# A change to a kernel

A Trainium2 kernel in raw Bass. Each change is traced through the code before it is run; then its result is given, and at the end why.

## The inputs

From the reference program:

~~~python
D_MODEL = 1024
BATCH = 1
SEQ = 128
DEPTH = 2
DEC_BATCH = 1
DEC_SEQ = 512
PAST_LEN = 128
GRID_W = 64
ROPE_THETA = 10000.0
Q_BLOCK = 128
EPS = 1e-6
D_MIX = D_MODEL
GROUP_W = D_MIX // 4
RW_HEADS = 4
RW_HEAD_DIM = GROUP_W // RW_HEADS
RW_DECAY_RANK = 64
RW_ICLR_RANK = 32
RW_GATE_RANK = 128
RW_DECAY_SCALE = 0.6065306597
MLA_HEADS = 4
MLA_NOPE_DIM = 64
MLA_ROPE_DIM = 32
MLA_V_DIM = GROUP_W // MLA_HEADS
MLA_QK_DIM = MLA_NOPE_DIM + MLA_ROPE_DIM
MLA_Q_RANK = 192
MLA_KV_RANK = 128
GQA_HEADS = 4
GQA_KV_HEADS = 2
GQA_HEAD_DIM = GROUP_W // GQA_HEADS
GQA_GROUP = GQA_HEADS // GQA_KV_HEADS
CONV_W = 3
IN_SPLITS = (
    GROUP_W, GROUP_W, GROUP_W,
    RW_DECAY_RANK, RW_DECAY_RANK,
    RW_ICLR_RANK, RW_ICLR_RANK,
    RW_GATE_RANK,
    MLA_Q_RANK, MLA_KV_RANK, MLA_ROPE_DIM,
    GQA_HEADS * GQA_HEAD_DIM, GQA_KV_HEADS * GQA_HEAD_DIM, GQA_KV_HEADS * GQA_HEAD_DIM,
    GROUP_W, GROUP_W, GROUP_W,
)
D_IN = 2720
PEER_HEADS = 8
PEER_N_KEYS = 128
~~~

The reference program's inputs, by name, type and shape:

~~~text
x_prompt: float32 [1, 128, 1024]
x_sample: float32 [1, 512, 1024]
state_rwkv: float32 [1, 2, 2, 4, 64, 64]
cache_mla_ckv: float32 [1, 2, 128, 128]
cache_mla_krope: float32 [1, 2, 128, 32]
cache_gqa_k: float32 [1, 2, 128, 2, 64]
cache_gqa_v: float32 [1, 2, 128, 2, 64]
c: float32 [1, 1024]
c_ctx: float32 [1024]
norm1_g: float32 [2, 1024]
norm2_g: float32 [2, 1024]
w_mod: float32 [2, 1024, 6144]
b_mod: float32 [2, 6144]
w_in: float32 [2, 1024, 2720]
w_out: float32 [2, 1024, 1024]
rw_w0: float32 [2, 2, 256]
rw_wu: float32 [2, 2, 64, 256]
rw_a0: float32 [2, 2, 256]
rw_au: float32 [2, 2, 32, 256]
rw_gu: float32 [2, 128, 256]
rw_kk: float32 [2, 256]
rw_ka: float32 [2, 256]
rw_rk: float32 [2, 4, 64]
rw_gn: float32 [2, 256]
mla_qa_g: float32 [2, 192]
mla_wuq: float32 [2, 192, 384]
mla_kva_g: float32 [2, 128]
mla_wukv: float32 [2, 128, 512]
mla_qn_g: float32 [2, 96]
mla_kn_g: float32 [2, 96]
gqa_qn_g: float32 [2, 64]
gqa_kn_g: float32 [2, 64]
conv_w: float32 [2, 3, 256]
conv_b: float32 [2, 256]
peer_wq: float32 [2, 1024, 2048]
peer_k1: float32 [2, 8, 128, 128]
peer_k2: float32 [2, 8, 128, 128]
peer_u: float32 [2, 16384, 1024]
peer_v: float32 [2, 16384, 1024]
~~~

## The kernel

This version passes the check below. Parts that the changes do not touch are left out, as marked.

~~~python
from contextlib import ExitStack, contextmanager
import numpy as np
import concourse.bass as bass
from concourse import mybir
F32 = mybir.dt.float32
U32 = mybir.dt.uint32
ALU = mybir.AluOpType
ACT = mybir.ActivationFunctionType
AX = mybir.AxisListType
P = 128
DEPTH, D, SEQ, DEC, PAST = 2, 1024, 128, 512, 128
TILES = (SEQ + DEC) // P
TOK = TILES * P
KC = D // P
EPS = 1e-6
GW = 256
HD = 64
D_IN = 2720
# ... lines 19 to 24 left out
FIRST_STAGE_SEMAPHORE = 160
# ... lines 26 to 51 left out
    before = [s < t, s > t]
# ... lines 53 to 66 left out
    row, col = (pos // 64).astype(np.float32), (pos % 64).astype(np.float32)
    parts = []
# ... lines 69 to 75 left out
class Marks:
    def __init__(self, sem, *names):
        self.sem, self.names, self.made = sem, names, 0
    def __call__(self, name, step=0):
        return self.sem, step * len(self.names) + self.names.index(name) + 1
    def one(self, name, step=0):
        self.made += 1
        assert self(name, step)[1] == self.made, (name, step, self.made)
        return 1
class Order:
    def __init__(self, eng, sem, base=0):
        self.eng, self.sem, self.base, self.n = eng, sem, base, 0
    def __call__(self, ins):
        self.mark(ins)
        self.after(0)
    def mark(self, ins):
        ins.then_inc(self.sem, 1)
        self.n += 1
    def after(self, lag):
        if self.n - lag > 0 or not isinstance(self.base, int) or self.base > 0:
            self.eng.wait_ge(self.sem, self.base + self.n - lag)
@contextmanager
def stage(nc):
    with ExitStack() as ctx:
        made = []
        def sem(name):
            made.append(ctx.enter_context(nc.semaphore(name, num=FIRST_STAGE_SEMAPHORE + len(made))))
            return made[-1]
# ... lines 104 to 107 left out
class Memory:
    def __init__(self):
        self.inp, self.out = {}, {}
def at_layer(ap, l):
    x = ap[bass.ds(l, 1)]
    names = "abcd"[:len(ap.shape) - 1]
    left = " ".join(names)
    right = f"(l {names[0]}) " + " ".join(names[1:])
    return x.rearrange(f"l {left} -> {right}")
def row(m, name, a=0, n=None):
    s, full = ROW[name]
    return m.rows[:, s + a:s + a + (full if n is None else n)]
def const(m, name, a=0, n=None, parts=P):
    s, full = CONST[name]
    return m.const[0:parts, s + a:s + a + (full if n is None else n)]
# ... lines 123 to 240 stand in the diff
        squares = Marks(sem("squares_summed"), "tile")
# ... lines 242 to 248 stand in the diff
        blocks = [(n, t, min(512, D_IN - n * 512)) for n in range(NB) for t in tiles]
        last_of = [max(i for i, b in enumerate(blocks) if b[0] == n) for n in range(NB)]
        def output(i):
            n, k, cols = blocks[i]
            return m.z[:, k, n * 512:n * 512 + cols]
        with nc.Block() as block:
            @block.sync
            def _(eng):
                src = at_layer(m.inp["w_in"], l).rearrange("(c p) n -> p c n", p=P)
                for n in range(NB):
                    cols = min(512, D_IN - n * 512)
                    if n >= 2:
                        eng.wait_ge(*made("block", last_of[n - 2]))
                    eng.dma_start(m.w[n % 2][:, :, 0:cols], src[:, :, n * 512:n * 512 + cols]).then_inc(w_loaded[n % 2], 16)
                    if n == 1:
                        eng.dma_start(m.rows[:, :], m.inp["rows"][l].partition_broadcast(P)).then_inc(rows_loaded, 16)
                        eng.dma_start(m.const[:, P:], m.inp["const"][:, P:]).then_inc(rows_loaded, 16)
                eng.wait_ge(rows_loaded, 32)
            @block.scalar
            def _(eng):
# ... lines 269 to 280 stand in the diff
                        kept[1].sem, kept[1].one("block", i // 2))
            @block.gpsimd
            def _(eng):
                eng.wait_ge(mean_ready, 1)
                eng.tensor_tensor(m.small[:, 16 + T0:16 + TILES], m.small[:, 8 + T0:8 + TILES], m.neg_half[:, T0:TILES],
                                  ALU.pow).then_inc(rstd_ready, 1)
            @block.vector
            def _(eng):
                eng.wait_ge(*squares("tile", len(tiles) - 1))
                eng.tensor_scalar(m.small[:, 8 + T0:8 + TILES], m.small[:, T0:TILES], EPS, None, ALU.add).then_inc(mean_ready, 1)
                eng.wait_ge(rstd_ready, 1)
                for t in tiles:
                    eng.tensor_scalar(XS[:, t, :], m.x[:, t, :], m.small[:, 16 + t:17 + t], None,
                                      ALU.mult).then_inc(scaled.sem, scaled.one("tile", t - T0))
                for c in range(KC):
                    eng.wait_ge(*turned("chunk", c))
                    eng.tensor_scalar(m.hT[:, c, LAT], m.ps[:, 2 * (c % 2), 0:LAT.stop - LAT.start],
                                      m.mod_col[l][:, 1, 1, c:c + 1], m.mod_col[l][:, 0, 1, c:c + 1],
                                      ALU.mult, ALU.add).then_inc(h_lat.sem, h_lat.one("chunk", c))
                for i in range(0, len(blocks), 2):
                    eng.wait_ge(*made("block", i))
                    eng.tensor_copy(output(i), m.ps[:, 4 + i % 4, 0:blocks[i][2]]).then_inc(
                        kept[0].sem, kept[0].one("block", i // 2))
            @block.tensor
            def _(eng):
                eng.wait_ge(*scaled("tile", len(tiles) - 1))
# ... lines 307 to 323 stand in the diff
                    if i >= 4:
                        eng.wait_ge(*kept[i % 2]("block", (i - 4) // 2))
                    for c in range(KC):
                        mm = eng.matmul(m.ps[:, 4 + i % 4, 0:cols], m.hT[:, c, k * P:(k + 1) * P],
                                        m.w[n % 2][:, c, 0:cols], start=(c == 0), stop=(c == KC - 1))
                    mm.then_inc(made.sem, made.one("block", i))
def stage_rwkv(nc, m, l):
    STEPS = TILES
    LANES = range(2)
# ... lines 333 to 343 left out
    with stage(nc) as sem:
        loaded, zeroed = sem("rwkv_weights_loaded"), sem("state_zeroed")
# ... lines 346 to 351 left out
        squares = [Marks(sem(f"squares{d}"), "sum") for d in LANES]
        ordered, act_ordered = sem("rwkv_order"), sem("rwkv_scalar_order")
        ident = const(m, "ident")
# ... lines 355 to 358 left out
        with nc.Block() as block:
            @block.sync
            def _(eng):
# ... lines 362 to 561 left out
            def _(eng):
                o = Order(eng, ordered)
                def prepare(part, d, n):
# ... lines 565 to 571 left out
                        eng.tensor_scalar(m.kn[d][:, 0:4], m.kn[d][:, 0:4], EPS, None, ALU.add).then_inc(squares[d].sem, squares[d].one("sum", n))
# ... lines 573 to 578 left out
                        eng.tensor_scalar(m.sg[d][:, :], m.sg[d][:, :], 0.5, 0.5, ALU.mult, ALU.add).then_inc(vec[d].sem, vec[d].one("gates", n))
# ... lines 580 to 613 left out
                    else:
# ... lines 615 to 621 left out
                        for q in range(2):
                            ins = eng.tensor_scalar(m.state_in[d][:, q, :], m.state[d][:, q, :], m.ends[d][:, 2 * q:2 * q + 1],
# ... lines 624 to 633 left out
                def keep(d, n):
                    eng.wait_ge(*pe[d]("end", n))
                    eng.tensor_copy(m.o[:, tile_of(n, d), d * GW:(d + 1) * GW], bank(d, 2)[:, 0:GW]).then_inc(vec[d].sem, vec[d].one("y_kept", n))
                    for q in range(2):
                        ins = eng.scalar_tensor_tensor(m.state[d][:, q, :], bank(d, 3)[:, q * P:(q + 1) * P],
# ... lines 639 to 655 left out
def rope(o, eng, x, half, cos, sin, tmp):
# ... lines 657 to 664 left out
    o(eng.tensor_tensor(x1, x1, t1, ALU.subtract))
# ... lines 666 to 672 stand in the diff
        mean1, norm1, rows1 = Marks(sem("first_mean"), "tile"), Marks(sem("first_norm"), "tile"), Marks(sem("first_rows"), "tile")
        turned, latents = Marks(sem("rows_turned"), "tile"), Marks(sem("latents_kept"), "tile")
        turned_kept = Marks(sem("gqa_heads_kept"), "tile")
# ... lines 676 to 678 left out
        gate_turned, gate_tanh, gate_ready, gated = (Marks(sem(f"out_gate_{n}"), "tile") for n in ("turned", "tanh", "ready", "multiplied"))
# ... lines 680 to 687 stand in the diff
        def heads4(ap):
            return ap.rearrange("p (h x) -> p h x", h=4)
        with nc.Block() as block:
            @block.sync
            def _(eng):
                wuq = at_layer(m.inp["mla_wuq"], l)
                eng.dma_start(m.wuq0, wuq[0:P, :]).then_inc(loaded, 16)
                eng.dma_start(m.wuq1, wuq[P:Q_RANK, :]).then_inc(loaded, 16)
                eng.dma_start(m.wukv, at_layer(m.inp["mla_wukv"], l)).then_inc(loaded, 16)
                eng.dma_start(m.cache_ckv, at_layer(m.inp["cache_mla_ckv"][0], l)).then_inc(loaded, 16)
# ... lines 698 to 711 stand in the diff
                eng.dma_start(at_layer(m.out["ckv"][0], l), m.cn).then_inc(kept_out, 16)
                eng.dma_start(at_layer(m.out["gqa_k"][0], l).rearrange("t h x -> t (h x)"), m.gqk[:, 4 * HD:6 * HD]).then_inc(kept_out, 16)
                eng.wait_ge(u_ready, 1)
                u, before, after = m.conv_u, m.conv_before, m.conv_after
                for a, b in ((0, 112), (112, P - 1)):
                    eng.dma_start(before[a + 1:b + 1, :, :], u[a:b, :, :]).then_inc(shifted, 16)
# ... lines 718 to 732 stand in the diff
                eng.wait_ge(shifted, 96)
            @block.scalar
            def _(eng):
                o = Order(eng, act_ordered)
# ... lines 737 to 795 left out
            def _(eng):
# ... lines 797 to 821 left out
                for i in range(STEPS):
# ... lines 823 to 832 left out
                    eng.tensor_tensor(m.small[:, 24 + lo:32], m.small[:, 16 + lo:24], m.neg_half[:, lo:8], ALU.pow).then_inc(norm2.sem, norm2.one("tile", i))
                    convolve(i - 1, 4, 7)
# ... lines 835 to 849 stand in the diff
                        eng.wait_ge(*rows1("tile", i))
                    if i > 0:
                        eng.wait_ge(*turned_kept("tile", i - 1))
# ... lines 853 to 859 left out
                def turn_gate(i):
                    if i < TILES:
                        if i > 0:
                            eng.wait_ge(*y_done("tile", i - 1))
                        eng.transpose(m.ps[:, 2, 0:P], m.z[:, i, ZGD:ZGD + P], ident).then_inc(gate_turned.sem, gate_turned.one("tile", i))
                def expand(i):
# ... lines 866 to 874 stand in the diff
                    eng.matmul(m.ps[:, 4, :], m.latT[:, 2 * P:3 * P], m.wukv, start=True, stop=True).then_inc(expanded.sem, expanded.one("tile", i))
# ... lines 876 to 886 left out
                eng.wait_ge(loaded, 112)
                turn(0)
                expand(0)
                turn_gate(0)
                for i in range(STEPS):
# ... lines 892 to 915 stand in the diff
                    eng.tensor_scalar(m.small[:, 0:8], m.small[:, 0:8], EPS, None, ALU.add).then_inc(mean1.sem, mean1.one("tile", t))
# ... lines 917 to 987 left out
                for i in range(STEPS):
                    if i + 1 < TILES:
                        first_mean(i + 1)
                    if i + 1 < STEPS:
                        rope_keys(i + 1)
                    if i < TILES:
# ... lines 994 to 1000 stand in the diff
                    if i < TILES:
                        out_gate(i)
# ... lines 1003 to 1012 stand in the diff
    def keys(t):
# ... lines 1014 to 1021 left out
    with stage(nc) as sem:
# ... lines 1023 to 1028 left out
        with nc.Block() as block:
            @block.sync
            def _(eng):
                for g in range(2):
                    for s in range(2):
                        eng.dma_start(m.gate[:, g, s, :], m.gates[l, g, s].partition_broadcast(P)).then_inc(gates_loaded, 16)
                eng.wait_ge(gates_loaded, 64)
            @block.tensor
            def _(eng):
# ... lines 1038 to 1206 left out
    def __init__(self, sem):
        self.first_scores = Marks(sem("first_scores_kept"), "heads")
        self.scores_loaded, self.keys_ranked = sem("next_scores_loaded"), sem("keys_ranked")
        self.experts_ready, self.best_shifted, self.best_exp_ready = sem("experts_ready"), sem("best_shifted"), sem("best_exp_ready")
# ... lines 1211 to 1216 left out
def stage_experts(nc, m, l):
    NB, PER = 4, 4
# ... lines 1219 to 1223 left out
        sems = RankSemaphores(sem)
# ... lines 1225 to 1228 left out
        squares, eps_added, rstd_ready = Marks(sem("squares_summed"), "tile"), Marks(sem("mean_square_ready"), "tile"), Marks(sem("rstd_ready"), "tile")
# ... lines 1230 to 1232 left out
        wq_first_loaded, w_loaded, keys_loaded = sem("wq_first_loaded"), [sem(f"wq_loaded{b}") for b in range(2)], sem("keys_loaded")
# ... lines 1234 to 1241 left out
        turned, diags_ready = sem("h_turned"), sem("weight_diagonals_ready")
# ... lines 1243 to 1301 left out
                    eng.tensor_tensor(x, x, m.out_tmp[i // 4 > 0][i % 2], ALU.add).then_inc(out_added.sem, out_added.one("block", i))
# ... lines 1303 to 1379 left out
                    eng.activation(m.q_first, m.ps[:, 6, :], ACT.Copy).then_inc(first_q_kept.sem, first_q_kept.one("block", n))
# ... lines 1381 to 1387 left out
                    eng.activation(m.q_rest[:, j % 2, :], m.ps[:, 2 + j % 2, :], ACT.Copy).then_inc(rest_q_kept.sem, rest_q_kept.one("list", j))
# ... lines 1389 to 1393 left out
                                   ACT.Copy).then_inc(rest_s_kept.sem, rest_s_kept.one("list", j))
                for c in range(KC):
                    eng.wait_ge(*o_turned("chunk", c))
                    eng.activation(m.hT[:, c, 0:P], m.ps[:, 2 * (c % 2) + 1, 0:P], ACT.Copy).then_inc(o_kept_a.sem, o_kept_a.one("chunk", c))
# ... lines 1398 to 1442 left out
                            in_kept.sem, in_kept.one("block", i))
# ... lines 1444 to 1478 left out
                    mm.then_inc(rest_q.sem, rest_q.one("list", j))
# ... lines 1480 to 1488 left out
                    mm.then_inc(rest_s.sem, rest_s.one("list", j))
# ... lines 1490 to 1500 left out
                    mm.then_inc(out_made.sem, out_made.one("block", i))
# ... lines 1502 to 1525 left out
                    mm.then_inc(first_q.sem, first_q.one("block", n))
# ... lines 1527 to 1534 left out
                    mm.then_inc(first_s.sem, first_s.one("block", n))
# ... lines 1536 to 1542 left out
                    mm.then_inc(o_turned.sem, o_turned.one("chunk", c))
# ... lines 1544 to 1584 left out
                        mm.then_inc(in_made.sem, in_made.one("block", i))
# ... lines 1586 to 1614 left out
                                      ALU.mult).then_inc(out_gated.sem, out_gated.one("block", i))
                for c in range(KC):
                    eng.wait_ge(*o_turned("chunk", c))
                    eng.tensor_copy(m.hT[:, c, P:TOK], m.ps[:, 2 * (c % 2), :]).then_inc(o_kept_v.sem, o_kept_v.one("chunk", c))
# ... lines 1619 to 1698 left out
def stage_finish(nc, m):
    with stage(nc) as sem:
        stored = sem("tokens_stored")
        with nc.Block() as block:
            @block.sync
            def _(eng):
                eng.dma_start(m.out["y_prompt"][0], m.x[:, 0, :]).then_inc(stored, 16)
                eng.dma_start(m.out["y_sample"][0].rearrange("(t p) d -> p t d", p=P), m.x[:, 1:TILES, :]).then_inc(stored, 16)
                eng.wait_ge(stored, 32)
def place(nc, ctx, m):
    def sb(name, shape, dt=F32):
        return ctx.enter_context(nc.sbuf_tensor(name, shape, dt))
    m.x = sb("x", [P, TILES, D])
    m.o = sb("o", [P, TILES, D])
    m.hT = sb("hT", [P, KC, TOK])
    m.z = sb("z", [P, TILES, D_IN])
    m.rows = sb("rows", [P, NROW])
    m.const = sb("const", [P, NCONST])
# ... lines 1717 to 1733 stand in the diff
    m.state_in = [sb(f"state_in{d}", [P, 2, P]) for d in range(2)]
    m.gu = sb("gu", [P, GW])
    hall = m.hT[:, :, :].rearrange("p c n -> p (c n)")
    lane = []
    for d, (region, at) in enumerate(((wall, 0), (hall, 0))):
# ... lines 1739 to 1814 left out
    m.sum = oall[:, 4096:5120]
# ... lines 1816 to 1822 left out
    m.next_xs = [oall[:, b * D:(b + 1) * D] for b in range(2)]
    m.row_loaded = [ctx.enter_context(nc.semaphore(f"row_loaded{s}")) for s in range(RING)]
# ... lines 1825 to 1833 stand in the diff
            stage_experts(nc, m, l)
        stage_finish(nc, m)
IN = ["x_prompt", "x_sample", "cache_mla_ckv", "cache_mla_krope", "cache_gqa_k", "cache_gqa_v",
      "b_mod", "w_mod", "w_in", "w_out", "rw_wu", "rw_au", "rw_gu", "mla_wuq", "mla_wukv", "peer_wq",
      "peer_u", "peer_v"]
def layout(inputs):
    a = {k: np.ascontiguousarray(np.asarray(inputs[k])) for k in IN}
    g = {k: np.asarray(v) for k, v in inputs.items()}
    cond = np.stack([g["c_ctx"], g["c"][0]], 1)
# ... lines 1843 to 1846 left out
    parts = {"rw_kk": g["rw_kk"], "rw_ka": g["rw_ka"], "wa0": wa0, "rw_rk": g["rw_rk"].reshape(DEPTH, GW),
# ... lines 1848 to 1861 left out
def declare(nc, arrays):
    m = Memory()
    for name, a in arrays.items():
        m.inp[name] = nc.dram_tensor("in_" + name, a.shape, F32, kind="ExternalInput").ap()
    m.gates = nc.dram_tensor("gates", (DEPTH, 2, 2, D), F32, kind="Internal").ap()
# ... lines 1867 to 1880 left out
~~~

## The check

Each version is built for the chip and then run in the instruction-level simulator with its race detector on. The run must end, and the outputs must be finite and agree with the reference within bounds. A version can fail by a data race, a semaphore race, a deadlock, NaN or inf, wrong values, a read of memory that it has not written, or a refusal by the build. The simulator fills memory that was never written with NaN and refuses most reads of bytes that still belong to an earlier tile.

## Change 1, to the kernel above

~~~diff
--- before.py
+++ after.py
@@ -123,118 +123,282 @@
 def bc(ap, axis, n):
     x = ap.unsqueeze(axis)
     return x.broadcast_to(tuple(n if i == axis else k for i, k in enumerate(x.shape)))
-MOD_CHUNKS = 6 * D // 512
 SHIFT_SCALE = (0, 1, 3, 4)
-class ModSemaphores:
-    def __init__(self, sem, slots):
-        self.params_loaded, self.w_loaded = sem("mod_params_loaded"), [sem(f"w_mod_loaded{b}") for b in range(slots)]
-        self.bias_loaded = [sem(f"mod_bias_loaded{b}") for b in range(4)]
-        self.made, self.row_kept = sem("mod_products_made"), Marks(sem("mod_row_kept"), "chunk")
-        self.turned, self.gates_stored = sem("mod_rows_turned"), sem("gates_stored")
-        self.ordered = sem("mod_order")
-def turned_chunks(i):
-    return sum(c // 2 in SHIFT_SCALE for c in range(i))
-def load_mod_bias(eng, m, l, sems, i):
-    eng.dma_start(m.mod_row[i % 4], m.inp["b_mod"][l, i * 512:(i + 1) * 512].partition_broadcast(2)).then_inc(sems.bias_loaded[i % 4], 16)
-def load_mod_params(eng, m, l, sems):
-    eng.dma_start(m.norm_g[:, :, :], m.inp["norm_g"][l]).then_inc(sems.params_loaded, 16)
-    for i in range(4):
-        load_mod_bias(eng, m, l, sems, i)
-def serve_mod_row(eng, m, l, sems, i):
-    if i // 2 in SHIFT_SCALE:
-        eng.wait_ge(sems.turned, turned_chunks(i + 1))
-    else:
-        eng.wait_ge(*sems.row_kept("chunk", i))
-        eng.dma_start(m.gates[l, i // 6, :, i % 2 * 512:(i % 2 + 1) * 512], m.mod_row[i % 4]).then_inc(sems.gates_stored, 16)
-        eng.wait_ge(sems.gates_stored, 16 * (i + 1 - turned_chunks(i + 1)))
-    if i + 4 < MOD_CHUNKS:
-        load_mod_bias(eng, m, l, sems, i + 4)
-def wait_mod_stores(eng, sems):
-    eng.wait_ge(sems.gates_stored, 64)
-    for b in range(4):
-        eng.wait_ge(sems.bias_loaded[b], 16 * (MOD_CHUNKS // 4))
-def keep_mod_row(eng, m, sems, i, bank):
-    eng.wait_ge(sems.bias_loaded[i % 4], 16 * (i // 4 + 1))
-    eng.tensor_tensor(m.mod_row[i % 4], bank, m.mod_row[i % 4], ALU.add).then_inc(sems.row_kept.sem, sems.row_kept.one("chunk", i))
-def turn_mod_row(eng, m, sems, i):
-    part, half = i // 2, i % 2
-    if part in SHIFT_SCALE:
-        eng.wait_ge(*sems.row_kept("chunk", i))
-        for q in range(4):
-            at = 2 * (SHIFT_SCALE.index(part) * KC + half * 4 + q)
-            mm = eng.transpose(m.mod_ps[:, at:at + 2], m.mod_row[i % 4][:, q * P:(q + 1) * P], const(m, "ident", 0, 2, parts=2))
-        mm.then_inc(sems.turned, 1)
-def finish_mod(eng, m, l, sems):
-    o = Order(eng, sems.ordered)
-    eng.wait_ge(sems.params_loaded, 16)
-    eng.wait_ge(sems.turned, turned_chunks(MOD_CHUNKS))
-    o(eng.tensor_copy(m.mod_col[l], m.mod_ps.rearrange("p (v c s) -> p v s c", v=4, s=2)))
-    for n in range(2):
-        scale = m.mod_col[l][:, 2 * n + 1, :, :]
-        o(eng.scalar_tensor_tensor(scale, scale, 1.0, bc(m.norm_g[:, n, :], 1, 2), ALU.add, ALU.mult))
-def stage_start(nc, m):
+def stage_begin(nc, m):
+    CHUNKS, NB = 4, -(-D_IN // 512)
+    PARTS = [(0, p) for p in range(2, 6)] + [(l, p) for l in range(1, DEPTH) for p in range(6)]
+    NP = len(PARTS)
+    BUFFERS = len(m.mod_piece)
+    TURNED = [q for q in range(NP) if PARTS[q][1] in SHIFT_SCALE]
+    STORED = [q for q in range(NP) if PARTS[q][1] not in SHIFT_SCALE]
+    SUM_BEHIND = dict(zip((1, 3, 5, 8, 11, 13, 15, 18, 20, 23), range(NP)))
+    CHUNK_BEFORE = {5: 2, 7: 3}
+    W_IN_BEFORE = {8: 0, 10: 1, 31: 2, 48: 3, 65: 4}
+    STORE_BEFORE = {23: 0, 46: 3, 72: 6}
+    blocks = [(n, t, min(512, D_IN - n * 512)) for n in range(NB) for t in range(TILES)]
+    ident = const(m, "ident")
     with stage(nc) as sem:
-        cond_loaded, loaded, const_loaded = sem("cond_loaded"), sem("start_loaded"), sem("const_loaded")
+        cond_loaded, ident_loaded, params_loaded = sem("cond_loaded"), sem("ident_loaded"), sem("mod_params_loaded")
+        x_loaded, rows_loaded, const_loaded = [sem(f"x_loaded{b}") for b in range(2)], sem("rows_loaded"), sem("const_loaded")
+        w_mod_loaded, w_in_loaded = [sem(f"w_mod_loaded{b}") for b in range(2)], [sem(f"w_in_loaded{b}") for b in range(2)]
+        piece_loaded, bias_loaded, gates_stored = [sem(f"mod_piece_loaded{b}") for b in range(BUFFERS)], sem("mod_bias_loaded"), sem("gates_stored")
         tanh_ready, cond_ready, ordered = sem("cond_tanh_ready"), sem("cond_ready"), sem("start_order")
-        mod = ModSemaphores(sem, 2)
+        bias_cleared, sum_steps = sem("bias_tile_cleared"), sem("mod_sum_steps")
+        chunk_made, chunk_kept, chunk_turned = Marks(sem("mod_chunk_made"), "chunk"), Marks(sem("mod_chunk_kept"), "chunk"), Marks(sem("mod_chunk_turned"), "chunk")
+        part_made, part_kept = Marks(sem("mod_part_made"), "part"), Marks(sem("mod_part_kept"), "part")
+        part_turned, part_done = Marks(sem("mod_part_turned"), "part"), Marks(sem("mod_part_done"), "part")
+        columns_ready, column_steps = sem("first_columns_ready"), sem("mod_column_steps")
+        squares, mean_ready, rstd_ready = Marks(sem("squares_summed"), "tile"), sem("mean_square_ready"), sem("rstd_ready")
+        scaled, turned, kept_x = Marks(sem("tile_scaled"), "tile"), Marks(sem("chunk_turned"), "chunk"), Marks(sem("turned_kept"), "chunk")
+        h_ctx, h_lat = sem("h_context_ready"), sem("h_latent_ready")
+        made, kept = Marks(sem("product_made"), "block"), Marks(sem("product_kept"), "block")
+        def wait_consumed(eng, q):
+            if q in TURNED:
+                eng.wait_ge(*part_turned("part", TURNED.index(q)))
+            else:
+                eng.wait_ge(gates_stored, 16 * (STORED.index(q) + 1))
         with nc.Block() as block:
             @block.sync
             def _(eng):
+                w_mod = m.inp["w_mod"][0].rearrange("(c p) n -> p c n", p=P)
+                w_in = at_layer(m.inp["w_in"], 0).rearrange("(c p) n -> p c n", p=P)
+                def load_chunk(i):
+                    eng.dma_start(m.w[i % 2], w_mod[:, :, i * 512:(i + 1) * 512]).then_inc(w_mod_loaded[i % 2], 16)
+                def load_piece(i):
+                    (l, part), c = PARTS[i // KC], i % KC
+                    if i >= BUFFERS:
+                        eng.wait_ge(sum_steps, 2 * (i - BUFFERS + 1))
+                    eng.dma_start(m.mod_piece[i % BUFFERS], m.inp["w_mod"][l, c * P:(c + 1) * P, part * D:(part + 1) * D]).then_inc(
+                        piece_loaded[i % BUFFERS], 16)
+                def load_bias(q):
+                    l, part = PARTS[q]
+                    if q > 0:
+                        eng.wait_ge(sum_steps, 2 * KC * (q - 1) + 2)
+                    eng.dma_start(m.mod_bias[0:1, :], m.inp["b_mod"][l, part * D:(part + 1) * D].unsqueeze(0)).then_inc(bias_loaded, 16)
+                def load_w_in(n):
+                    cols = min(512, D_IN - n * 512)
+                    if n < 2:
+                        eng.wait_ge(*chunk_made("chunk", n + 2))
+                    else:
+                        eng.wait_ge(*made("block", (n - 1) * TILES - 1))
+                    eng.dma_start(m.w[n % 2][:, :, 0:cols], w_in[:, :, n * 512:n * 512 + cols]).then_inc(w_in_loaded[n % 2], 16)
+                def store_gate(q):
+                    l, part = PARTS[q]
+                    eng.wait_ge(*part_kept("part", q))
+                    eng.dma_start(m.gates[l, part // 3, :, :], m.part_row[q % 2]).then_inc(gates_stored, 16)
                 eng.dma_start(m.cond[:, :, :], m.inp["cond"]).then_inc(cond_loaded, 16)
-                w_mod = m.inp["w_mod"][0].rearrange("(c p) n -> p c n", p=P)
-                for i in range(MOD_CHUNKS):
-                    if i >= 2:
-                        eng.wait_ge(mod.made, i - 1)
-                    eng.dma_start(m.w[i % 2], w_mod[:, :, i * 512:(i + 1) * 512]).then_inc(mod.w_loaded[i % 2], 16)
-                    if i == 0:
-                        eng.dma_start(m.const[:, 0:P], m.inp["const"][:, 0:P]).then_inc(const_loaded, 16)
-                    if i == 1:
-                        load_mod_params(eng, m, 0, mod)
-                    if i == 3:
-                        eng.dma_start(m.x[:, 0, :], m.inp["x_prompt"][0]).then_inc(loaded, 16)
-                        eng.dma_start(m.x[:, 1:TILES, :], m.inp["x_sample"][0].rearrange("(t p) d -> p t d", p=P)).then_inc(loaded, 16)
-                    if i >= 3:
-                        serve_mod_row(eng, m, 0, mod, i - 3)
-                for i in range(MOD_CHUNKS - 3, MOD_CHUNKS):
-                    serve_mod_row(eng, m, 0, mod, i)
-                wait_mod_stores(eng, mod)
-                eng.wait_ge(loaded, 32)
+                load_chunk(0)
+                eng.dma_start(m.x[:, 0, :], m.inp["x_prompt"][0]).then_inc(x_loaded[0], 16)
+                eng.dma_start(m.x[:, 1:TILES, :], m.inp["x_sample"][0].rearrange("(t p) d -> p t d", p=P)).then_inc(x_loaded[1], 16)
+                eng.dma_start(m.const[:, 0:P], m.inp["const"][:, 0:P]).then_inc(ident_loaded, 16)
+                load_chunk(1)
+                eng.wait_ge(bias_cleared, 1)
+                load_bias(0)
+                load_piece(0)
+                load_piece(1)
+                for l in range(DEPTH):
+                    eng.dma_start(m.norm_g[:, l, :, :], m.inp["norm_g"][l]).then_inc(params_loaded, 16)
+                eng.dma_start(m.chunk_bias, m.inp["b_mod"][0, 0:CHUNKS * 512].partition_broadcast(2)).then_inc(params_loaded, 16)
+                load_piece(2)
+                load_piece(3)
+                for i in range(BUFFERS, NP * KC):
+                    if i in CHUNK_BEFORE:
+                        eng.wait_ge(*chunk_made("chunk", CHUNK_BEFORE[i] - 2))
+                        load_chunk(CHUNK_BEFORE[i])
+                    if i in W_IN_BEFORE:
+                        load_w_in(W_IN_BEFORE[i])
+                    if i in STORE_BEFORE:
+                        store_gate(STORE_BEFORE[i])
+                    load_piece(i)
+                    if i == 20:
+                        eng.dma_start(m.rows[:, :], m.inp["rows"][0].partition_broadcast(P)).then_inc(rows_loaded, 16)
+                    if i % KC == BUFFERS and i // KC + 1 < NP:
+                        load_bias(i // KC + 1)
+                load_w_in(NB - 1)
+                store_gate(STORED[-1])
+                wait_consumed(eng, NP - 2)
+                eng.wait_ge(gates_stored, 16 * len(STORED))
+                eng.dma_start(m.const[:, P:], m.inp["const"][:, P:]).then_inc(const_loaded, 16)
+                eng.wait_ge(rows_loaded, 16)
+                eng.wait_ge(const_loaded, 16)
+            @block.gpsimd
+            def _(eng):
+                eng.memset(m.mod_bias, 0.0).then_inc(bias_cleared, 1)
+                eng.wait_ge(*squares("tile", TILES - 1))
+                eng.tensor_scalar(m.small[:, 8:8 + TILES], m.small[:, 0:TILES], EPS, None, ALU.add).then_inc(mean_ready, 1)
+                eng.wait_ge(mean_ready, 1)
+                eng.wait_ge(cond_ready, 1)
+                eng.tensor_tensor(m.small[:, 16:16 + TILES], m.small[:, 8:8 + TILES], m.neg_half[:, 0:TILES], ALU.pow).then_inc(rstd_ready, 1)
             @block.scalar
             def _(eng):
                 eng.wait_ge(cond_loaded, 16)
                 eng.activation(m.cond_tanh, m.cond[:, :, :], ACT.Tanh, scale=0.5).then_inc(tanh_ready, 1)
+                for t in range(TILES):
+                    eng.wait_ge(x_loaded[min(t, 1)], 16)
+                    eng.activation(m.begin_xs[t], m.x[:, t, :], ACT.Square, scale=float(D) ** -0.5,
+                                   accum_out=m.small[:, t:t + 1]).then_inc(squares.sem, squares.one("tile", t))
+                eng.wait_ge(rstd_ready, 1)
+                eng.wait_ge(*squares("tile", TILES - 1))
+                for t in range(TILES):
+                    eng.activation(m.begin_xs[t], m.x[:, t, :], ACT.Copy, scale=m.small[:, 16 + t:17 + t]).then_inc(
+                        scaled.sem, scaled.one("tile", t))
+                for c in range(KC):
+                    eng.wait_ge(*turned("chunk", c))
+                    eng.activation(m.hT[:, c, 0:P], m.ps[:, 2 * (c % 2) + 1, 0:P], ACT.Copy)
+                    eng.activation(m.hT[:, c, P:TOK], m.ps[:, 2 * (c % 2), :], ACT.Copy).then_inc(kept_x.sem, kept_x.one("chunk", c))
+                eng.wait_ge(*kept_x("chunk", KC - 1))
+                eng.wait_ge(columns_ready, 1)
+                for c in range(KC):
+                    ins = eng.activation(m.hT[:, c, 0:P], m.hT[:, c, 0:P], ACT.Identity, scale=m.mod_col[0][:, 1, 0, c:c + 1],
+                                         bias=m.mod_col[0][:, 0, 0, c:c + 1])
+                ins.then_inc(h_ctx, 1)
+                for i, (n, t, cols) in enumerate(blocks):
+                    eng.wait_ge(*made("block", i))
+                    eng.activation(m.z[:, t, n * 512:n * 512 + cols], m.ps[:, 4 + i % 4, 0:cols], ACT.Copy).then_inc(kept.sem, kept.one("block", i))
+                    if i in SUM_BEHIND:
+                        q = SUM_BEHIND[i]
+                        eng.wait_ge(*part_made("part", q))
+                        if q >= 2:
+                            wait_consumed(eng, q - 2)
+                        eng.activation(m.part_row[q % 2], m.ps[0:2, 0:2, :].rearrange("s b n -> s (b n)"), ACT.Copy).then_inc(
+                            part_kept.sem, part_kept.one("part", q))
             @block.tensor
             def _(eng):
-                eng.wait_ge(cond_ready, 1)
-                for i in range(MOD_CHUNKS):
-                    eng.wait_ge(mod.w_loaded[i % 2], 16 * (i // 2 + 1))
+                def chunk(i):
+                    eng.wait_ge(w_mod_loaded[i % 2], 16 * (i // 2 + 1))
                     if i >= 2:
-                        eng.wait_ge(*mod.row_kept("chunk", i - 2))
+                        eng.wait_ge(*chunk_kept("chunk", i - 2))
                     for c in range(KC):
                         mm = eng.matmul(m.ps[0:2, 6 + i % 2, :], m.cond[:, c, :], m.w[i % 2][:, c, :], start=(c == 0), stop=(c == KC - 1))
-                    mm.then_inc(mod.made, 1)
+                    mm.then_inc(chunk_made.sem, chunk_made.one("chunk", i))
+                def turn_chunk(i):
+                    eng.wait_ge(*chunk_kept("chunk", i))
+                    for k in range(4):
+                        at = 2 * (4 * i + k)
+                        mm = eng.transpose(m.ps[:, 5, at:at + 2], m.chunk_bias[:, i * 512 + k * P:i * 512 + (k + 1) * P],
+                                           const(m, "ident", 0, 2, parts=2))
+                    mm.then_inc(chunk_turned.sem, chunk_turned.one("chunk", i))
+                def sum_part(q):
+                    eng.wait_ge(sum_steps, 2 * KC * (q + 1))
+                    if q > 0:
+                        eng.wait_ge(*part_kept("part", q - 1))
+                    for b in range(2):
+                        for s in range(2):
+                            mm = eng.matmul(m.ps[0:2, b, :], m.small[:, 29 - s:31 - s], m.mod_sum[q % 2][s][:, b * 512:(b + 1) * 512],
+                                            start=(s == 0), stop=(s == 1))
+                    mm.then_inc(part_made.sem, part_made.one("part", q))
+                def turn_part(q):
+                    k = TURNED.index(q)
+                    eng.wait_ge(*part_kept("part", q))
+                    if k >= 2:
+                        eng.wait_ge(*part_done("part", k - 2))
+                    for c in range(KC):
+                        mm = eng.transpose(m.ps[:, 2 + k % 2, 2 * c:2 * c + 2], m.part_row[q % 2][:, c * P:(c + 1) * P],
+                                           const(m, "ident", 0, 2, parts=2))
+                    mm.then_inc(part_turned.sem, part_turned.one("part", k))
+                eng.wait_ge(cond_ready, 1)
+                for i in range(3):
+                    chunk(i)
+                    if i == 0:
+                        eng.wait_ge(ident_loaded, 16)
+                    else:
+                        turn_chunk(i - 1)
+                eng.wait_ge(*scaled("tile", TILES - 1))
+                for c in range(KC):
+                    if c >= 2:
+                        eng.wait_ge(*kept_x("chunk", c - 2))
+                    eng.transpose(m.ps[:, 2 * (c % 2) + 1, 0:P], m.begin_xs[0][:, c * P:(c + 1) * P], ident)
+                    for t in range(1, TILES):
+                        mm = eng.transpose(m.ps[:, 2 * (c % 2), (t - 1) * P:t * P], m.begin_xs[t][:, c * P:(c + 1) * P], ident)
+                    mm.then_inc(turned.sem, turned.one("chunk", c))
+                turn_chunk(2)
+                chunk(3)
+                turn_chunk(3)
+                eng.wait_ge(h_ctx, 1)
+                for i, (n, t, cols) in enumerate(blocks):
+                    if t == 0:
+                        eng.wait_ge(w_in_loaded[n % 2], 16 * (n // 2 + 1))
                     if i == 1:
-                        eng.wait_ge(const_loaded, 16)
-                    if i >= 1:
-                        turn_mod_row(eng, m, mod, i - 1)
-                turn_mod_row(eng, m, mod, MOD_CHUNKS - 1)
+                        eng.wait_ge(h_lat, 1)
+                    if i >= 4:
+                        eng.wait_ge(*kept("block", i - 4))
+                    for c in range(KC):
+                        mm = eng.matmul(m.ps[:, 4 + i % 4, 0:cols], m.hT[:, c, t * P:(t + 1) * P], m.w[n % 2][:, c, 0:cols],
+                                        start=(c == 0), stop=(c == KC - 1))
+                    mm.then_inc(made.sem, made.one("block", i))
+                    if i - 1 in SUM_BEHIND and SUM_BEHIND[i - 1] in TURNED:
+                        turn_part(SUM_BEHIND[i - 1])
+                    if i in SUM_BEHIND:
+                        sum_part(SUM_BEHIND[i])
             @block.vector
             def _(eng):
-                o = Order(eng, ordered)
+                o, col = Order(eng, ordered), Order(eng, column_steps)
                 o(eng.memset(m.neg_half[:, :], -0.5))
+                o(eng.memset(m.small[:, 28:31], 0.0))
+                o(eng.memset(m.small[:, 29:30], 1.0))
                 eng.wait_ge(tanh_ready, 1)
                 o(eng.tensor_scalar(m.cond_tanh, m.cond_tanh, 0.5, 0.5, ALU.mult, ALU.add))
                 eng.tensor_tensor(m.cond[:, :, :], m.cond[:, :, :], m.cond_tanh, ALU.mult).then_inc(cond_ready, 1)
-                for i in range(MOD_CHUNKS):
-                    eng.wait_ge(mod.made, i + 1)
-                    keep_mod_row(eng, m, mod, i, m.ps[0:2, 6 + i % 2, :])
-                finish_mod(eng, m, 0, mod)
+                eng.wait_ge(cond_ready, 1)
+                def keep_chunk(i):
+                    if i == 0:
+                        eng.wait_ge(params_loaded, 16 * (DEPTH + 1))
+                    eng.wait_ge(*chunk_made("chunk", i))
+                    bias = m.chunk_bias[:, i * 512:(i + 1) * 512]
+                    eng.tensor_tensor(bias, m.ps[0:2, 6 + i % 2, :], bias, ALU.add).then_inc(chunk_kept.sem, chunk_kept.one("chunk", i))
+                def keep_columns():
+                    eng.wait_ge(*chunk_turned("chunk", CHUNKS - 1))
+                    col(eng.tensor_copy(m.mod_col[0][:, 0:2, :, :], m.ps[:, 5, 0:4 * KC].rearrange("p (v c s) -> p v s c", v=2, s=2)))
+                    scale = m.mod_col[0][:, 1, :, :]
+                    eng.scalar_tensor_tensor(scale, scale, 1.0, bc(m.norm_g[:, 0, 0, :], 1, 2), ALU.add, ALU.mult).then_inc(columns_ready, 1)
+                    eng.wait_ge(columns_ready, 1)
+                    eng.wait_ge(*kept_x("chunk", KC - 1))
+                    for c in range(KC):
+                        ins = eng.tensor_scalar(m.hT[:, c, P:TOK], m.hT[:, c, P:TOK], m.mod_col[0][:, 1, 1, c:c + 1],
+                                                m.mod_col[0][:, 0, 1, c:c + 1], ALU.mult, ALU.add)
+                    ins.then_inc(h_lat, 1)
+                def keep_part(q):
+                    (l, part), k = PARTS[q], TURNED.index(q)
+                    v = SHIFT_SCALE.index(part)
+                    eng.wait_ge(*part_turned("part", k))
+                    ins = eng.tensor_copy(m.mod_col[l][:, v, :, :], m.ps[:, 2 + k % 2, 0:2 * KC].rearrange("p (c s) -> p s c", s=2))
+                    if v % 2 == 1:
+                        col(ins)
+                        scale = m.mod_col[l][:, v, :, :]
+                        ins = eng.scalar_tensor_tensor(scale, scale, 1.0, bc(m.norm_g[:, l, v // 2, :], 1, 2), ALU.add, ALU.mult)
+                    ins.then_inc(part_done.sem, part_done.one("part", k))
+                def add_piece(i):
+                    q, c = i // KC, i % KC
+                    if c == 0:
+                        eng.wait_ge(bias_loaded, 16 * (q + 1))
+                        if q >= 2:
+                            eng.wait_ge(*part_made("part", q - 2))
+                    eng.wait_ge(piece_loaded[i % BUFFERS], 16 * (i // BUFFERS + 1))
+                    for s in range(2):
+                        total = m.mod_sum[q % 2][s]
+                        if 2 * i + s >= 2:
+                            eng.wait_ge(sum_steps, 2 * i + s - 1)
+                        eng.scalar_tensor_tensor(total, m.mod_piece[i % BUFFERS], m.cond[:, c, s:s + 1], m.mod_bias if c == 0 else total,
+                                                 ALU.mult, ALU.add).then_inc(sum_steps, 1)
+                for i in range(NP * KC):
+                    if i in (2, 4):
+                        keep_chunk(i // 2 - 1)
+                    if i == 8:
+                        keep_chunk(2)
+                        keep_chunk(3)
+                        keep_columns()
+                    if i >= 2 * KC and i % KC == 2 and i // KC - 2 in TURNED:
+                        keep_part(i // KC - 2)
+                    add_piece(i)
+                for q in (NP - 2, NP - 1):
+                    if q in TURNED:
+                        keep_part(q)
 PROJECTED_AHEAD = TILES - 1
 def stage_norm_project(nc, m, l):
     NB = -(-D_IN // 512)
     XS = m.o
-    tiles = list(range(TILES)) if l == 0 else list(range(PROJECTED_AHEAD, TILES))
-    T0, latent = tiles[0], [t for t in tiles if t > 0]
+    tiles = list(range(PROJECTED_AHEAD, TILES))
+    T0, latent = tiles[0], tiles
     LAT = slice(latent[0] * P, (latent[-1] + 1) * P)
     with stage(nc) as sem:
         w_loaded = [sem(f"w_loaded{b}") for b in range(2)]
@@ -242,7 +406,7 @@
         mean_ready, rstd_ready = sem("mean_square_ready"), sem("rstd_ready")
         scaled = Marks(sem("tile_scaled"), "tile")
         turned = Marks(sem("chunk_turned"), "chunk")
-        h_lat, h_ctx = Marks(sem("h_latent_ready"), "chunk"), Marks(sem("h_context_ready"), "chunk")
+        h_lat = Marks(sem("h_latent_ready"), "chunk")
         made = Marks(sem("product_made"), "block")
         rows_loaded = sem("rows_loaded")
         kept = [Marks(sem("product_kept_by_vector"), "block"), Marks(sem("product_kept_by_scalar"), "block")]
@@ -269,12 +433,6 @@
                 for t in tiles:
                     eng.activation(XS[:, t, :], m.x[:, t, :], ACT.Square, scale=float(D) ** -0.5,
                                    accum_out=m.small[:, t:t + 1]).then_inc(squares.sem, squares.one("tile", t - T0))
-                if T0 == 0:
-                    for c in range(KC):
-                        eng.wait_ge(*turned("chunk", c))
-                        eng.activation(m.hT[:, c, 0:P], m.ps[:, 2 * (c % 2) + 1, 0:P], ACT.Identity,
-                                       scale=m.mod_col[l][:, 1, 0, c:c + 1],
-                                       bias=m.mod_col[l][:, 0, 0, c:c + 1]).then_inc(h_ctx.sem, h_ctx.one("chunk", c))
                 for i in range(1, len(blocks), 2):
                     eng.wait_ge(*made("block", i))
                     eng.activation(output(i), m.ps[:, 4 + i % 4, 0:blocks[i][2]], ACT.Copy).then_inc(
@@ -307,17 +465,11 @@
                 for c in range(KC):
                     if c >= 2:
                         eng.wait_ge(*h_lat("chunk", c - 2))
-                        if T0 == 0:
-                            eng.wait_ge(*h_ctx("chunk", c - 2))
-                    if T0 == 0:
-                        eng.transpose(m.ps[:, 2 * (c % 2) + 1, 0:P], XS[:, 0, c * P:(c + 1) * P], const(m, "ident"))
                     for t in latent:
                         mm = eng.transpose(m.ps[:, 2 * (c % 2), t * P - LAT.start:(t + 1) * P - LAT.start], XS[:, t, c * P:(c + 1) * P],
                                            const(m, "ident"))
                     mm.then_inc(turned.sem, turned.one("chunk", c))
                 eng.wait_ge(*h_lat("chunk", KC - 1))
-                if T0 == 0:
-                    eng.wait_ge(*h_ctx("chunk", KC - 1))
                 for i, (n, k, cols) in enumerate(blocks):
                     if i == 0 or blocks[i - 1][0] != n:
                         eng.wait_ge(w_loaded[n % 2], 16 * (n // 2 + 1))
@@ -666,7 +818,6 @@
     o(eng.tensor_tensor(x2, x2, t2, ALU.add))
 def stage_mix(nc, m, l):
     STEPS = TILES + 1
-    CHUNKS = MOD_CHUNKS if l + 1 < DEPTH else 0
     with stage(nc) as sem:
         loaded, kept_out, stored = sem("attn_loaded"), sem("caches_kept_out"), sem("caches_stored")
         squares1 = Marks(sem("first_squares"), "tile")
@@ -680,8 +831,6 @@
         y_squares, y_norm, y_done = Marks(sem("y_squares"), "tile"), Marks(sem("y_norm"), "tile"), Marks(sem("y_done"), "tile")
         ordered, act_ordered = sem("mix_order"), sem("mix_scalar_order")
         u_ready, shifted, conv_ordered = sem("conv_u_ready"), sem("conv_u_shifted"), sem("conv_order")
-        if CHUNKS:
-            mod = ModSemaphores(sem, len(m.w_mod))
         ident = const(m, "ident")
         def slot(i):
             return {0: 0, TILES: 1}.get(i, i + 1)
@@ -698,14 +847,6 @@
                 eng.dma_start(m.cache_krope, at_layer(m.inp["cache_mla_krope"][0], l)).then_inc(loaded, 16)
                 eng.dma_start(m.cache_k, at_layer(m.inp["cache_gqa_k"][0], l).rearrange("t h x -> t (h x)")).then_inc(loaded, 16)
                 eng.dma_start(m.cache_v, at_layer(m.inp["cache_gqa_v"][0], l).rearrange("t h x -> t (h x)")).then_inc(loaded, 16)
-                def load_piece(i):
-                    n, c = i // KC, i % KC
-                    eng.dma_start(m.w_mod[i % len(m.w_mod)], m.inp["w_mod"][l + 1, c * P:(c + 1) * P, n * 512:(n + 1) * 512]).then_inc(
-                        mod.w_loaded[i % len(m.w_mod)], 16)
-                if CHUNKS:
-                    load_mod_params(eng, m, l + 1, mod)
-                    for i in range(len(m.w_mod)):
-                        load_piece(i)
                 eng.dma_start(at_layer(m.out["krope"][0], l), m.z[:, 0, ZKR:ZKR + ROPE]).then_inc(stored, 16)
                 eng.dma_start(at_layer(m.out["gqa_v"][0], l).rearrange("t h x -> t (h x)"), m.z[:, 0, ZVG:ZVG + 2 * HD]).then_inc(stored, 16)
                 eng.wait_ge(*rows1("tile", 0))
@@ -718,15 +859,6 @@
                     eng.dma_start(after[a:b, :, :], u[a + 1:b + 1, :, :]).then_inc(shifted, 16)
                 eng.dma_start(before[0:1, 2:TILES, :], u[P - 1:P, 1:TILES - 1, :]).then_inc(shifted, 16)
                 eng.dma_start(after[P - 1:P, 1:TILES - 1, :], u[0:1, 2:TILES, :]).then_inc(shifted, 16)
-                if CHUNKS:
-                    for i in range(len(m.w_mod), CHUNKS * KC):
-                        eng.wait_ge(mod.made, i - len(m.w_mod) + 1)
-                        load_piece(i)
-                        if i % KC == KC - 1 and i // KC >= 3:
-                            serve_mod_row(eng, m, l + 1, mod, i // KC - 3)
-                    for i in range(CHUNKS - 3, CHUNKS):
-                        serve_mod_row(eng, m, l + 1, mod, i)
-                    wait_mod_stores(eng, mod)
                 eng.wait_ge(stored, 32)
                 eng.wait_ge(kept_out, 32)
                 eng.wait_ge(loaded, 112)
@@ -835,15 +967,6 @@
                 conv.after(0)
             @block.tensor
             def _(eng):
-                def modulation(i, pieces):
-                    if i < CHUNKS:
-                        if i > 0 and 0 in pieces:
-                            eng.wait_ge(*mod.row_kept("chunk", i - 1))
-                        for c in pieces:
-                            at, turn = (i * KC + c) % len(m.w_mod), (i * KC + c) // len(m.w_mod)
-                            eng.wait_ge(mod.w_loaded[at], 16 * (turn + 1))
-                            eng.matmul(m.ps[0:2, 7, :], m.cond[:, c, :], m.w_mod[at], start=(c == 0),
-                                       stop=(c == KC - 1)).then_inc(mod.made, 1)
                 def turn(i):
                     token = i < TILES
                     if token:
@@ -866,9 +989,6 @@
                     eng.wait_ge(*latents("tile", i))
                     if i > 0:
                         eng.wait_ge(*expanded_kept("tile", i - 1))
-                    for c in (2 * i - 4, 2 * i - 3):
-                        if 0 <= c < CHUNKS:
-                            turn_mod_row(eng, m, mod, c)
                     if i < TILES:
                         eng.matmul(m.ps[:, 3, 0:4 * QK], m.latT[:, 0:P], m.wuq0, start=True, stop=False)
                         eng.matmul(m.ps[:, 3, 0:4 * QK], m.latT[0:64, P:2 * P], m.wuq1, start=False, stop=True)
@@ -892,24 +1012,15 @@
                     if i + 1 < STEPS:
                         turn(i + 1)
                         expand(i + 1)
-                    modulation(2 * i, range(0, 5))
                     if i < TILES:
                         eng.wait_ge(*gate_ready("tile", i))
                         eng.matmul(m.ps[:, 2, P:P + GW], m.gdT, m.gu[:, :], start=True, stop=True).then_inc(gated.sem, gated.one("tile", i))
                     turn_heads(i)
-                    modulation(2 * i, range(5, KC))
                     turn_gate(i + 1)
-                    modulation(2 * i + 1, range(KC))
-                for c in range(max(2 * STEPS - 4, 0), CHUNKS):
-                    turn_mod_row(eng, m, mod, c)
             @block.vector
             def _(eng):
                 o = Order(eng, ordered)
                 y, tmp, bonus = m.y_out, m.y_tmp, m.y_bonus
-                def keep_modulation(i):
-                    if 0 <= i < CHUNKS:
-                        eng.wait_ge(mod.made, KC * (i + 1))
-                        keep_mod_row(eng, m, mod, i, m.ps[0:2, 7, :])
                 def first_mean(t):
                     eng.wait_ge(*squares1("tile", t))
                     o(eng.tensor_reduce(m.small[:, 2:8], m.sq1.rearrange("p (h x) -> p h x", h=6), AX.X, ALU.add))
@@ -994,7 +1105,6 @@
                         out_squares(i)
                     if i + 1 < TILES:
                         first_rows(i + 1)
-                    keep_modulation(2 * i - 1)
                     if i < TILES:
                         out_bonus(i)
                     second_mean(i)
@@ -1003,10 +1113,6 @@
                     second_rows(i)
                     if i < TILES:
                         out_done(i)
-                    keep_modulation(2 * i)
-                keep_modulation(2 * STEPS - 1)
-                if CHUNKS:
-                    finish_mod(eng, m, l + 1, mod)
 def stage_attention(nc, m, l):
     UNITS = [(t, kind, h) for t in range(TILES) for kind in range(2) for h in range(4)]
     N = len(UNITS)
@@ -1717,17 +1823,20 @@
     m.gate = sb("gate", [P, 2, 2, D])
     mod_col = sb("mod_col", [P, DEPTH, 4, 2, KC])
     m.mod_col = [mod_col[:, l, :, :, :] for l in range(DEPTH)]
-    m.norm_g = sb("norm_g", [P, 2, KC])
+    m.norm_g = sb("norm_g", [P, DEPTH, 2, KC])
     m.cond = sb("cond", [P, KC, 2])
     m.small = sb("small", [P, 32])
     m.neg_half = sb("neg_half", [P, 16])
     wall = sb("w", [P, 2 * KC * 512])
     m.ps = ctx.enter_context(nc.psum_tensor("ps", [P, 8, 512], F32))
     m.w = [wall[:, b * KC * 512:(b + 1) * KC * 512].rearrange("p (c n) -> p c n", c=KC) for b in range(2)]
-    m.mod_ps = m.ps[:, 0, 384:384 + 8 * KC]
-    m.w_mod = [m.gate[:, 0, b // 2, b % 2 * 512:(b % 2 + 1) * 512] for b in range(4)]
-    m.mod_row = [m.const[0:2, P + b * 512:P + (b + 1) * 512] for b in range(4)]
+    m.mod_piece = [m.gate[:, b // 2, b % 2, :] for b in range(4)]
+    m.mod_sum = [[m.o[:, 2 * b + s, :] for s in range(2)] for b in range(2)]
+    m.mod_bias = m.o[:, TILES - 1, :]
+    m.part_row = [m.const[0:2, P + b * D:P + (b + 1) * D] for b in range(2)]
     zall = m.z[:, :, :].rearrange("p t n -> p (t n)")
+    m.begin_xs = [zall[:, t * D:(t + 1) * D] for t in range(TILES)]
+    m.chunk_bias = zall[0:2, TILES * D:TILES * D + 2048]
     m.latT = sb("latT", [P, 384])
     m.cond_tanh = m.latT[:, 256:256 + 2 * KC].rearrange("p (c s) -> p c s", c=KC)
     m.state = [sb(f"state{d}", [P, 2, P]) for d in range(2)]
@@ -1825,9 +1934,10 @@
 def build(nc, m):
     with ExitStack() as ctx:
         place(nc, ctx, m)
-        stage_start(nc, m)
+        stage_begin(nc, m)
         for l in range(DEPTH):
-            stage_norm_project(nc, m, l)
+            if l > 0:
+                stage_norm_project(nc, m, l)
             stage_rwkv(nc, m, l)
             stage_mix(nc, m, l)
             stage_attention(nc, m, l)
~~~

### Trace

1. Inventory, in diff order.
- The mod helper functions go and `stage_begin` replaces `stage_start`. It uses about 40 semaphores from 160 up, all eight PSUM banks, `m.w`, `m.gate`, `m.o`, `m.z`, `m.const[0:2]`, `m.small` and `m.hT`.
- `stage_norm_project` now covers only tile 4, and `h_ctx` goes.
- `stage_mix` loses all modulation.
- `place`: `norm_g` doubles (64 B more per partition), and there are new views `mod_piece` (gate), `mod_sum` (o tiles 0-3), `mod_bias` (o tile 4), `part_row` (const P..P+2048), `begin_xs` (z 0..5120) and `chunk_bias` (z 5120..7168, two partitions).
- `build` calls `stage_norm_project` only for l > 0.

2. Constants by hand. PARTS = (0,2..5),(1,0..5), so NP = 10. TURNED = 1,2,4,5,7,8 and STORED = 0,3,6,9. BUFFERS = 4, there are 80 pieces, and 30 blocks with n = i//5.

3. Piece ring. `load_piece(i)` waits `sum_steps` ≥ 2(i-3). Piece 4 waits 2 (both adds of piece 0), and piece 79 waits 152 (adds through piece 75). That frees exactly its buffer. `piece_loaded[b]` has one DMA in flight, and the vector waits 16*(i//4+1). Step k = 2i+s waits k-1, so step k-2, which wrote the same `total`, is complete. At c == 0, q >= 2 waits `part_made(q-2)`, freeing `mod_sum[q%2]`.

4. Is the bias row overwritten early, or counted 128 times? GpSimd clears all of `mod_bias`, Sync waits `bias_cleared`, and the DMA writes row 0 only, so the partition sum counts it once. `load_bias(q)` waits 16(q-1)+2, both first adds of q-1. It is issued after pieces 4,12,...,68, giving q = 1..9. `bias_loaded` 16(q+1) matches.

5. Reduction operands. `m.small[:, 28:31]` is 0,1,0, and each memset is followed by the `o` wait. s=0 takes columns 29:31 = [1,0] and s=1 takes 28:30 = [0,1]. Rows 0 and 1 receive totals 0 and 1, with start on s=0 only. PE reads them after `cond_ready`, which follows both memsets. GpSimd and scalar touch columns 0-4, 8-12 and 16-20 only.

6. Opening order: can Sync, vector and PE lock? PE: chunk 0, ident, chunk 1, turn 0, chunk 2 (needs kept 0 and load at i=5), turn 1. Vector keeps chunk 0 before piece 2 and chunk 1 before piece 4. Sync at i=5 waits chunk_made 0, at i=7 made 1, at i=8 made 2, at i=10 made 3. Chunk 3 follows `turn_chunk(2)`, which needs kept 2 at vector i=8, after pieces 0..7. Those are issued before Sync reaches 8. `scaled` depends on x, squares, GpSimd and `cond_ready` only. `params_loaded` 48 = two norm_g DMAs plus chunk_bias, all issued before i=4. No cycle.

7. Block section. w_in loads: n=0 after chunk 2 (`m.w[0]`), n=1 after chunk 3 (`m.w[1]`), then n=2..5 after blocks 4, 9, 14, 19, the last readers of each buffer. PE's w_in waits for n=5 are 48 = three loads. Loads 2, 3, 4 come before pieces 31, 48, 65.
- Part 2 behind block 5 needs sum_steps 48, that is piece 23; Sync first does `store_gate(0)`, which needs part_kept(0) from block 1. Scalar at part 2 then waits gates_stored 16, already issued.
- Add 26 needs part 1 turned, at block 4. Piece 31 and w_in(2) need add 27 and block 4.
- Middle: add 48 needs part 4 (block 11, n=2, w_in(2) issued at 31). Add 50 needs `part_turned` k=2 after block 12, and piece 48's w_in(3) needs only block 9.
- Add 64 needs part 6 behind block 15, n=3, issued at 48. Add 58 needs part 5 turned at block 14.
- End: add 72 needs part 7 (block 18); add 74 needs part 7 turned at block 19. Part 8 behind block 20 needs w_in(4), issued at 65; its consumed wait is gates_stored 48, issued at 72. Part 9 behind block 23 needs sum_steps 160, and w_in(5) follows the last piece, before block 25. No cycle closes.

8. Is `gates_stored` ambiguous? Store 3 waits part_kept(3), and scalar had waited 16 at part 2. Store 6 follows the 32 waited at part 5, store 9 the 48 at part 8. Each wait has one meaning. `part_row[q%2]` is rewritten only after `wait_consumed(q-2)`. The final const DMA over it follows `wait_consumed(8)` and gates_stored 64.

9. PSUM. x transposes use banks 0/1 for even c and 2/3 for odd, with a wait on `kept_x(c-2)`. Chunks use 6/7 with chunk_kept(i-2), and turn_chunk uses bank 5. Block 0 enters bank 4 after `h_ctx`. Block 1 enters bank 5 only after `h_lat`, which follows the vector's copy of bank 5 through its own `columns_ready` wait. Blocks 2 and 3 enter 6 and 7 after turn_chunk(2), (3) waited the vector's reads. Sums use 0/1 behind part_kept(q-1), and turns 2/3 behind part_done(k-2). The last x reads of 0-3 precede `h_ctx`. Two engines never meet in one bank.

10. z aliasing. Block 0 output lands on `begin_xs[0]`, block 2 output (5440..5952) on `chunk_bias`. The scalar write waits `made`; PE had issued all transposes and turn_chunk(3) earlier, and the Trainium skill's TensorE page says MATMULs complete in program order. Closed for reads; the vector's writes are behind chunk_kept(3).

11. Does one increment cover both `hT` copies? The increment stands on the second ACTIVATE only. The Trainium skill's PSUM page calls the ScalarE queue strict FIFO, and an engine-attached update fires on completion; the pair writes disjoint bytes and the increment is on the later one. The in-place Identity then waits `kept_x` last, and the vector's in-place pass waits it too. Its halves are disjoint from scalar's.

12. Values. Chunk column 2(4i+k) equals v*16+2c+s, matching "(v c s)". keep_part puts parts 3 and 4 at v = 2, 3 and uses `norm_g[:, l, v//2]`; scale parts 1 and 4 are v = 1, 3 and get the +1. Gates go to [l, part//3], as the old i//6 did. part_done runs k=0..5 in order at adds 26, 34, 50, 58, 74 and the tail, so the `one` asserts hold.

13. Legality. `ACT.Copy` with a [P,1] scale: the ScalarE page gives scale as immediate or pointer for every function; the bias stays immediate. GpSimd works in SBUF only and waits `mean_ready` before the pow. Each vector op has at most one PSUM input, and its SBUF inputs all start at partition 0.

14. Removed waits. In `stage_mix`, l = 1 already ran with CHUNKS = 0, so every mod wait was absent there and the rest of the order stood. In `stage_norm_project`, l = 1 had T0 = 4 and skipped the h_ctx lines. For layer 0, rows and const are now loaded and waited in `stage_begin`; `neg_half` is set there. `mod_col[1]` has its own storage. Other users of removed names in left-out lines cannot be seen.

15. Weighing. No fault is found. The riskiest new access is block 1's write into bank 5 and the z outputs over `begin_xs`/`chunk_bias`. The first is closed by `eng.wait_ge(h_lat, 1)`, the second by `eng.wait_ge(*made("block", i))`. The long three-way interleaving of Sync, PE and vector was the main deadlock risk and runs through by hand. The forecast is a pass, with residual doubt on unseen lines.

Verdict before the run: it passes the check (chance of passing: 86 in 100).

### Result

The version passed the check. It also gave the right result on a Trainium2 chip.

## Why change 1 passed

A near version deadlocked:

~~~text
DeadlockException: Deadlock detected!
simulate(): machine quiescent with 25 timeline(s) still parked — deadlock:
  core 0 I-1402: parked on SemWait { wait: SyncWait { sync_type: semaphore, id: 96, ant_name: Some("barrier_Pool_Activation_PE_DVE_SP_gather"), wait_mode: sem_ge_imm, wait_value: Some(4), wait_reg: None }, receive_overhead_ns: 8 }
  core 0 I-322: parked on SemWait { wait: SyncWait { sync_type: semaphore, id: 189, ant_name: Some("first_columns_ready"), wait_mode: sem_ge_imm, wait_value: Some(1), wait_reg: None }, receive_overhead_ns: 8 }
[cut]
~~~

From that version to this one:

~~~diff
--- before.py
+++ after.py
@@ -133,5 +133,6 @@
     STORED = [q for q in range(NP) if PARTS[q][1] not in SHIFT_SCALE]
     SUM_BEHIND = dict(zip((1, 3, 5, 8, 11, 13, 15, 18, 20, 23), range(NP)))
-    W_IN_BEFORE = {31: 2, 48: 3, 65: 4}
+    CHUNK_BEFORE = {5: 2, 7: 3}
+    W_IN_BEFORE = {8: 0, 10: 1, 31: 2, 48: 3, 65: 4}
     STORE_BEFORE = {23: 0, 46: 3, 72: 6}
     blocks = [(n, t, min(512, D_IN - n * 512)) for n in range(NB) for t in range(TILES)]
@@ -177,5 +178,7 @@
                 def load_w_in(n):
                     cols = min(512, D_IN - n * 512)
-                    if n >= 2:
+                    if n < 2:
+                        eng.wait_ge(*chunk_made("chunk", n + 2))
+                    else:
                         eng.wait_ge(*made("block", (n - 1) * TILES - 1))
                     eng.dma_start(m.w[n % 2][:, :, 0:cols], w_in[:, :, n * 512:n * 512 + cols]).then_inc(w_in_loaded[n % 2], 16)
@@ -199,11 +202,8 @@
                 load_piece(2)
                 load_piece(3)
-                for i in range(2, CHUNKS):
-                    eng.wait_ge(*chunk_made("chunk", i - 2))
-                    load_chunk(i)
-                for n in range(2):
-                    eng.wait_ge(*chunk_made("chunk", n + 2))
-                    load_w_in(n)
                 for i in range(BUFFERS, NP * KC):
+                    if i in CHUNK_BEFORE:
+                        eng.wait_ge(*chunk_made("chunk", CHUNK_BEFORE[i] - 2))
+                        load_chunk(CHUNK_BEFORE[i])
                     if i in W_IN_BEFORE:
                         load_w_in(W_IN_BEFORE[i])
~~~

The easiest place to break is Sync's single instruction order in the opening. PE runs `turn_chunk(2)` before `chunk(3)`. `turn_chunk(2)` waits for `chunk_kept` of chunk 2, and the vector engine runs `keep_chunk(2)` only at `if i == 8:`, after adding pieces 0 to 7.

In the near version, Sync issued pieces 0 to 3, then ran `for n in range(2):` with `eng.wait_ge(*chunk_made("chunk", n + 2))`. The n = 1 trip waits for chunk 3 before piece 4 is issued. The vector engine waits for piece 4, PE waits for chunk 2 to be kept, and Sync waits for PE, which closes a cycle. `keep_columns()` never runs, so the wait on `first_columns_ready` for 1 stays parked, as the message shows. The waiter I-322 is likely Scalar's `eng.wait_ge(columns_ready, 1)`. The message's printed part does not show the Sync, PE or vector waits.

Here `CHUNK_BEFORE = {5: 2, 7: 3}` and `W_IN_BEFORE = {8: 0, 10: 1, ...}` move those waits into the piece loop. Before the wait for chunk 3, pieces 0 to 9 are issued, and the vector engine needs only 0 to 7. The wait for chunk 2, before piece 8, needs only chunk 0 kept and loads that Sync has issued before piece 8. The rule comes from the code: a queue must not wait for a result that needs a load standing later in the same queue.

The trace in hindsight. The forecast was right. Step 6 decided it: it placed chunk 3 behind `turn_chunk(2)`, that behind the keep at i = 8, and pieces 0..7 before Sync's wait. Step 7 carried the same check through the later blocks. Recounted: `load_piece(79)` waits 2 × 76 = 152; `sum_part(2)` waits 48; the last gate wait is 64; `first_columns_ready` comes out as semaphore 189, as in the message. Step 11 rested on strict FIFO for two ScalarE writes under one increment, although a FIFO queue does not by itself state completion order; the run with the race detector and the chip result raised no fault there. Step 14 left removed names in unprinted lines open; the build and run settle that.

To carry over. When loads for several consumers share one DMA queue and a wait is placed among them, list every load that the awaited result needs through the other engines, and check that each is issued before that wait.
